# A change to a kernel

A Trainium2 kernel in raw Bass. Each change is traced through the code before it is run; then its result is given, and at the end why.

## The inputs

From the reference program:

~~~python
D_MODEL = 1024
BATCH = 1
SEQ = 1024
DEPTH = 1
ML_H = 4
ML_HD = D_MODEL // 8
ML_W = ML_H * ML_HD
ML_CONV = 4
ML_CHUNK = 64
ATT_H = 8
ATT_KV = 2
ATT_HD = 64
ATT_W = ATT_H * ATT_HD
WINDOW = 128
ATT_BLOCK = WINDOW
ROPE_THETA = 10000.0
MIX_W = ML_W + ATT_W
IN_COLS = 4 * ML_W + 2 * ML_H + ATT_W + 2 * ATT_KV * ATT_HD
D_FF = 2816
FFN_CONV = 3
N_MOD = 6
RMS_EPS = 1e-6
HEAD_DIM = 64
N_Q_HEADS = 8
N_KV_HEADS = 2
Q_PER_KV = N_Q_HEADS // N_KV_HEADS
ATTN_WIDTH = N_Q_HEADS * HEAD_DIM
KV_WIDTH = N_KV_HEADS * HEAD_DIM
ROPE_PAIRS = HEAD_DIM // 4
Q_BLOCK = 128
POOL_WINDOWS = (2, 4, 8, 16)
N_POOL_GROUPS = len(POOL_WINDOWS)
POOL_WIDTH = D_MODEL - ATTN_WIDTH
POOL_GROUP_DIM = POOL_WIDTH // N_POOL_GROUPS
MIX_WIDTH = ATTN_WIDTH + POOL_WIDTH
IN_WIDTH = ATTN_WIDTH + 2 * KV_WIDTH + POOL_WIDTH
D_FF_2 = ((8 * D_MODEL // 3 + 255) // 256) * 256
GRID_W = 64
EPS = 1e-6
_drawn_inputs = setup_inputs
def setup_inputs(seed=0):
    out = dict(first_inputs(seed))
    for name, value in second_inputs(seed + 1).items():
        if name != "x":
            out[name + "_2"] = value
    return out
def setup_inputs(seed=0):
    import zlib
    import numpy as np
    out = dict(_drawn_inputs(seed))
    spreads = {}
    factors = {'pre_mix_g': 3.751,
     'ml_conv_b': 8.0,
     'ml_i_b': 200.0,
     'ml_norm_g': 7.46,
     'attn_sinks': 8.0,
     'attn_norm_g': 4.042,
     'post_mix_g': 3.787,
     'pre_ffn_g': 2.773,
     'ffn_conv_b': 6.994,
     'post_ffn_g': 3.962,
     'norm1_g_2': 2.774,
     'q_norm_g_2': 8.0,
     'k_norm_g_2': 8.0,
     'pool_b_2': 6.442,
     'pool_scale_2': 3.127,
     'norm2_g_2': 7.709}
    for name, (base, spread) in spreads.items():
        noise = np.random.default_rng([zlib.crc32(name.encode()), seed]).standard_normal(out[name].shape)
        drawn = base * np.exp(spread * noise) if base else spread * noise
        out[name] = __import__('jax').numpy.asarray(drawn.astype(out[name].dtype))
    for name, factor in factors.items():
        out[name] = (out[name] * factor).astype(out[name].dtype)
    return out
~~~

## The kernel

This version passes the check below. Parts that the changes do not touch are left out, as marked.

~~~python
import math
from contextlib import ExitStack
import concourse.bass as bass
from concourse import mybir
F32 = mybir.dt.float32
F32R = mybir.dt.float32r
ALU = mybir.AluOpType
ACT = mybir.ActivationFunctionType
AX = mybir.AxisListType
P = 128
D = 1024
T = 1024
DK = D // P
NB = T // P
HALF = 512
FF = 2816
FT = FF // P
# ... lines 18 to 54 left out
    def half(self, mul=1, add=0):
        return At(self.off // 2, self.i, self.per // 2).val(mul, add)
# ... lines 57 to 79 left out
def block_kernel(nc, a, out):
    ctx = ExitStack()
    with ctx:
# ... lines 83 to 120 left out
        with nc.sbuf_tensor("chunk_work", [P, DK * T], F32) as chunk_work:
            pass
        hhi = sb("hhi", [P, DK, T], F32R)
        with nc.sbuf_tensor("lead_work", [P, DK * T], F32) as lead_work:
            pass
        hlo = sb("hlo", [P, DK, T], F32R)
# ... lines 127 to 226 left out
        def half(h):
            return slice(h * HALF, (h + 1) * HALF)
        def product_by_tiles(pe, acc, w, between, passed=None):
            s = w.off % RING
            pe.wait_ge(lo_done, w.val(add=1 + RAW))
            for k in range(DK):
# ... lines 233 to 242 left out
                elif passed:
# ... lines 244 to 321 left out
        class Norm:
# ... lines 323 to 338 left out
            def act_rstd(self, act, r):
                nc.scalar.activation(self.rstd[r], self.sums[r], ACT.Ln, bias=eps, scale=1.0 / D).then_inc(self.log_done, 1)
                act.wait_ge(self.log_done, r + 1)
                nc.scalar.activation(self.rstd[r], self.rstd[r], ACT.Exp, scale=-0.5).then_inc(self.rstd_done, 1)
            def act(self, act):
                last = self.rounds - 1
                if last == 1:
                    self.act_rstd(act, 0)
# ... lines 347 to 406 left out
        with nc.Block("setup") as block:
# ... lines 408 to 498 left out
            def _(act):
# ... lines 500 to 527 left out
                norm_mix.act_rstd(act, 0)
# ... lines 529 to 558 left out
        class HalfNorm:
            def __init__(self, name, src, gain, shift, full, y=None, y_gain=None, x_in=None, x_back=None,
# ... lines 561 to 567 left out
                self.added = [sem(f"{name}_squares_added{r}") for r in range(self.rounds)]
# ... lines 569 to 598 left out
            def square(self, act, r, k, h, src):
                tok = self.columns(r, k, h)
                if r == 1:
                    act.wait_ge(self.x_sum, h * DK + k + 1)
                if k >= 3 and not (r == 0 and k == DK - 1):
                    act.wait_ge(self.added[r], self.n_added(r, k - 2, h))
                nc.scalar.activation(cbuf[:, self.slot(r, k), tok], src[:, tok], ACT.Square).then_inc(self.squared[r], 1)
            def x_squares(self, act, h, ks):
                for k in ks:
                    self.square(act, 1, k, h, self.src[:, k, :])
            def add_squares(self, pool, r, h, ks):
                for k in ks:
# ... lines 611 to 613 left out
                    if k > 1:
                        pool.wait_ge(self.added[r], self.n_added(r, k - 1, h))
                    nc.gpsimd.tensor_tensor(total, total, cbuf[:, self.slot(r, k), tok], ALU.add).then_inc(self.added[r], 1)
            def pe_sums(self, pe, r, h):
                first = self.n_total(r)
                pe.wait_ge(self.added[r], self.n_added(r, first - 1, h))
# ... lines 620 to 627 left out
            def act_rstd(self, act, r, h):
                act.wait_ge(self.summed[r], h + 1)
                root = self.rstd(r, h)
                nc.scalar.activation(root, self.sums(r, h), ACT.Ln, bias=eps, scale=1.0 / D).then_inc(self.log_done, 1)
                self.logs += 1
                act.wait_ge(self.log_done, self.logs)
                nc.scalar.activation(root, root, ACT.Exp, scale=-0.5).then_inc(self.rstd_done[r], 1)
            def dve_y(self, dve, h, ks):
                tok, n0 = half(h), h * DK
                for k in ks:
                    if k == 0:
                        dve.wait_ge(self.rstd_done[0], h + 1)
                    if k < DK:
                        if k >= 2:
                            dve.wait_ge(self.x_sum, n0 + k - 1)
                        nc.vector.scalar_tensor_tensor(out=self.scaled_y[h][k % 2], in0=self.y[:, k, tok],
                                                       scalar=self.y_gain(k), in1=self.rstd(0, h), op0=ALU.mult,
                                                       op1=ALU.mult).then_inc(self.y_scaled, 1)
                    if k == 1 and h == 0:
                        dve.wait_ge(self.x_back, 16 * self.back_parts)
                    if k >= 1:
                        dve.wait_ge(self.y_scaled, n0 + k)
                        nc.vector.tensor_tensor(self.src[:, k - 1, tok], self.x_in[:, k - 1, tok],
                                                self.scaled_y[h][(k - 1) % 2], ALU.add).then_inc(self.x_sum, 1)
# ... lines 652 to 782 left out
        def in_sp(sp):
# ... lines 784 to 786 left out
            for t in range(4, N_IN + 4):
# ... lines 788 to 799 left out
                if t == N_IN - 1:
                    sp.wait_ge(rows_stored, 16)
                    sp.wait_ge(late_reduced, 6 - ADA_FIRST)
                    for c in range(0, NB, 2):
                        two = slice(c * P, (c + 2) * P)
                        sp.dma_start(row_bc[:, :, two], rows_dram[:, two].partition_broadcast(P))\
# ... lines 806 to 850 left out
        def in_act(act):
# ... lines 852 to 856 left out
            for t in range(N_IN):
# ... lines 858 to 880 left out
                elif kind == "conv":
                    if t < 10:
                        act.wait_ge(spilled[t % 4], 48 if t >= 8 else 32)
                    elif t < 12:
# ... lines 885 to 890 left out
                elif kind == "v":
# ... lines 892 to 916 left out
        def in_dve(dve):
# ... lines 918 to 964 left out
            for t in range(N_IN):
# ... lines 966 to 990 left out
                for m in late_at(t):
# ... lines 992 to 995 left out
                    elif seg >= 2:
# ... lines 997 to 1305 left out
        def attention(name, full, stage, ka, va, mix=None, following=None):
# ... lines 1307 to 1427 left out
            with nc.Block(name) as block:
# ... lines 1429 to 1492 left out
                def _(act):
# ... lines 1494 to 1511 left out
                    def body(n, more):
                        for e in range(per_n):
# ... lines 1514 to 1529 left out
                            elif gr is not None:
# ... lines 1531 to 1534 left out
                        elif not more:
# ... lines 1536 to 1774 left out
        class Mix:
            def __init__(self):
                self.squared, self.added, self.summed, self.log_done, self.rstd_done = (
# ... lines 1778 to 1794 left out
            def pool_add(self, pool, pair, h=0):
                total = self.square_of(h, 2 * pair)
                pool.wait_ge(self.squared, 4 * h + 2 * pair + 2)
                nc.gpsimd.tensor_tensor(total, total, self.square_of(h, 2 * pair + 1), ALU.add).then_inc(self.added, 1)
# ... lines 1799 to 1801 left out
            def pe_sum(self, pe, h):
                for pair in range(2):
                    pe.wait_ge(self.added, 2 * h + pair + 1)
# ... lines 1805 to 1910 left out
        class OutFirst(OutProjection):
            def take(self, act, t, h, acc):
                tok = slice(0, T) if t < 4 else half(h)
                self.norm.square(act, 0, t, h, acc)
                return nc.scalar.activation(y1[:, t, tok], acc[:, tok], ACT.Copy)
            def act(self, act):
# ... lines 1917 to 1933 left out
                norm.act_rstd(act, 0, 0)
                norm.x_squares(act, 0, range(0, 1))
                second(0)
                split(0)
                norm.x_squares(act, 0, range(1, 4))
                second(1)
                split(1)
                norm.x_squares(act, 0, range(4, DK))
                second(2)
                split(2)
                norm.act_rstd(act, 1, 0)
# ... lines 1945 to 1949 left out
                norm.act_rstd(act, 0, 1)
                norm.act_operands(act, 0, range(7, DK))
                norm.x_squares(act, 1, range(DK))
                norm.act_rstd(act, 1, 1)
                norm.act_operands(act, 1, range(DK))
            def dve(self, dve):
# ... lines 1956 to 1961 left out
                norm.dve_y(dve, 0, range(0, 4))
                split(0)
                norm.dve_y(dve, 0, range(4, 8))
                split(1)
                norm.dve_y(dve, 0, range(8, DK + 1))
# ... lines 1967 to 1970 left out
                norm.dve_y(dve, 1, range(DK + 1))
# ... lines 1972 to 1986 left out
        class SplitFeedForward:
            PAIRS = FT
            Q = FT // 2
# ... lines 1990 to 2001 left out
            COL1 = 1
            def __init__(self, name, base, y, lead, norm, gate_w, val_w, v0, down_w, finish):
                self.base, self.y, self.lead, self.norm, self.finish = base, y, lead, norm, finish
                self.gate_w, self.val_w, self.v0, self.down_w = gate_w, val_w, v0, down_w
                self.F = {x: sem(f"{name}_{x}") for x in (
                    "raw0", "raw1", "wsum", "whi", "wlo", "tsum", "thi", "tlo", "mm", "gate", "first", "copied", "summed", "hsum",
                    "stored", "tstored", "dload0", "dload1", "dsum", "dstored", "usum", "mixed", "unit0", "unit1", "unit2", "unit3", "hi", "lo", "mm2",
                    "taken", "added", "xadd", "x_in0", "x_in1", "x_in2", "x_in3")}
                self.hid_blocks = nc.dram_tensor(name + "_blocks", (7, self.Q, P, HALF), F32, kind="Internal").ap()
                self.down_sums = nc.dram_tensor(name + "_sums", (self.Q, P, HALF), F32, kind="Internal").ap()
                over_hi, over_lo = (v[:, :].rearrange("p (k t) -> p k t", t=T) for v in (chunk_work, lead_work))
                self.th, self.tl, self.x_in = sum_hi, sum_lo, over_hi
                self.sums = [ar(64, HALF), ar(66, HALF), ar(68, HALF), shared[:, 2048:2560]]
                self.hid = [over_hi[:, 2 * i:2 * i + 2, half(1)] for i in range(2)]
                at = ((base + 3) % RING) * D + HALF
                self.tb = [over_lo[:, i, half(1)] for i in range(3)] + [row_lo[:, at:at + HALF]]
                self.second = [over_lo[:, 4 + i, half(0)] for i in range(4)]
                self.rows3 = [[over_lo[:, i, half(0)] for i in range(3)],
                              [over_lo[:, 3, half(0)], over_lo[:, 3, half(1)], row_hi[:, at:at + HALF]]]
# ... lines 2021 to 2045 left out
            def summed(self, eng, n, what):
                at = {"u2": 0 if n else 1, "u4": 2, "c22": 3, "c21": 4, "product0": 5, "c12": 6,
                      "product1": 7 if n == self.PAIRS - 3 else 8}[what]
                eng.wait_ge(self.F["summed"], 7 * n + at)
            def added(self, eng, i, n):
                eng.wait_ge(self.F["added"], 4 * {1: 0, 3: 1, 4: 2, 5: 3, 6: 4}[i] + n + 1)
# ... lines 2052 to 2063 left out
            def m_free(self, eng, u):
                if u < 8:
                    eng.wait_ge(self.F["mm"], 7 * (self.PAIRS - 3) + (2, 3, 5, 6)[u // 2])
                else:
                    eng.wait_ge(self.F["mm2"], self.multiplied2(u - 8))
            def w_free(self, eng, u):
                if u < 7:
                    eng.wait_ge(self.F["mm"], 7 * (self.PAIRS - 3) + u + 1)
# ... lines 2072 to 2080 left out
            def row(self, n, col):
                return self.y[:, n, half(self.COL1 if col == 1 else 1 - self.COL1)]
# ... lines 2083 to 2089 left out
            def store_hidden(self, sp, q):
                F = self.F
                if q == 0:
                    sp.wait_ge(F["first"], 2)
                else:
                    self.summed(sp, 2 * q - 1, "product1")
                he, ho = self.hid
                one, two = self.COL1, 1 - self.COL1
                for i, v in ((0, he[:, one, :]), (1, ho[:, one, :]), (2, ho[:, two, :])):
                    sp.dma_start(self.hid_blocks[i, q], v).then_inc(F["stored"], 16)
            def store_hidden_sums(self, sp, q):
                F = self.F
                sp.wait_ge(F["hsum"], 4 * q + 4)
                for i, v in enumerate(self.tb):
                    sp.dma_start(self.hid_blocks[3 + i, q], v).then_inc(F["tstored"], 16)
# ... lines 2105 to 2119 left out
            def load_unit(self, sp, u):
# ... lines 2121 to 2129 left out
                sp.dma_start(shared[:, s * HALF:(s + 1) * HALF], self.hid_blocks[block, q]).then_inc(F["unit" + str(s)], 16)
            def sp(self, sp):
# ... lines 2132 to 2137 left out
                for j in range(2, self.PAIRS):
                    if j + 2 < self.PAIRS:
# ... lines 2140 to 2142 left out
                    if j % 2 == 0:
                        self.store_hidden(sp, j // 2 - 1)
                        self.store_hidden_sums(sp, j // 2 - 1)
                sp.wait_ge(F["wlo"], 7 * (self.PAIRS - 2))
                sp.wait_ge(F["stored"], 48 * (self.Q - 1))
                for u in range(self.UNITS):
                    if u == 9:
                        self.store_hidden(sp, self.Q - 1)
                    elif u == self.Q - 1:
                        sp.wait_ge(F["stored"], 48 * self.Q)
                    elif u == self.Q + 1:
                        self.store_hidden_sums(sp, self.Q - 1)
                    elif u == 2 * self.Q:
# ... lines 2156 to 2158 left out
                    if turn == 0 and 0 <= q < self.Q:
                        if q == 0:
                            sp.wait_ge(F["mm"], 7 * (self.PAIRS - 3) + 1)
# ... lines 2162 to 2164 left out
                    if u in self.X_UNITS:
                        if u == self.X_UNITS[0]:
                            sp.wait_ge(F["mm"], 7 * (self.PAIRS - 2))
# ... lines 2168 to 2175 left out
            def pe_pair(self, pe, j):
                F, n = self.F, j - 2
                for e in range(7):
# ... lines 2179 to 2185 left out
                    elif e == 1 and n >= 2:
                        self.summed(pe, n - 2, "u4")
                    elif e == 2:
# ... lines 2189 to 2192 left out
                    elif e == 3:
                        self.copied(pe, n, "c1")
                    elif e == 4:
                        self.summed(pe, n, "u2")
                    elif e == 5:
                        self.copied(pe, n, "c7")
                    elif e == 6 and n >= 2:
# ... lines 2200 to 2211 left out
            def pe_unit(self, pe, u):
# ... lines 2213 to 2215 left out
                if q == 0 and i in (0, 2):
                    self.c11_out(pe, self.PAIRS - 4 + i // 2)
                    self.summed(pe, self.PAIRS - 4 + i // 2, "c12")
                fresh = q == 0 and i != 1
                for n in range(4):
                    if q == 0:
                        if i in (1, 4):
                            pe.wait_ge(F["taken"], n + (1 if i == 1 else 5))
                        elif i > 2:
                            self.added(pe, {3: 1, 5: 3, 6: 4}[i], n)
# ... lines 2226 to 2235 left out
            def pe_last_units(self, pe):
                F, a, b = self.F, self.UNITS - 2, self.UNITS - 1
                pe.wait_ge(F["lo"], 2 * b + 2)
                for n in range(4):
                    if n == 3 and self.finish:
                        self.added(pe, 6, 0)
# ... lines 2242 to 2244 left out
            def pe(self, pe):
# ... lines 2246 to 2248 left out
                for j in range(2, self.PAIRS):
                    self.pe_pair(pe, j)
                self.pe_units(pe)
            def pe_units(self, pe):
                for u in range(self.UNITS - 2):
                    self.pe_unit(pe, u)
                    b = u - 6 * self.Q - 4
                    if b == 0:
                        self.added(pe, 5, 3)
# ... lines 2258 to 2260 left out
                    elif b == NB // 2:
                        self.finish.pe_right(pe)
                self.pe_last_units(pe)
                for n in range(1, 4):
                    self.added(pe, 6, n)
# ... lines 2266 to 2308 left out
            def act(self, act):
                F, last = self.F, self.PAIRS - 1
# ... lines 2311 to 2324 left out
                for j in range(2, self.PAIRS):
# ... lines 2326 to 2337 left out
                    else:
                        self.summed(act, n - 2, "product1")
# ... lines 2340 to 2363 left out
            def dve_first(self, dve, p):
# ... lines 2365 to 2367 left out
                nc.vector.tensor_tensor(self.hid[p], acc, g, ALU.mult).then_inc(self.F["first"], 1)
            def dve_product(self, dve, j, h):
# ... lines 2370 to 2375 left out
                else:
                    if j % 2 == 0:
                        dve.wait_ge(F["stored"], 48 * (j // 2))
                    self.copied(dve, n, "g2")
                    self.summed(dve, n, "c22")
                nc.vector.tensor_tensor(self.hid[j % 2][:, h, :], self.gate_of(j)[:, half(h)], self.val_of(j)[:, half(h)],
# ... lines 2382 to 2387 left out
                nc.vector.tensor_tensor(g, g, self.bank(j, 3), ALU.add).then_inc(F["summed"], 1)
# ... lines 2389 to 2403 left out
            def dve_ended(self, dve, i):
                F = self.F
                if i in (None, 0, 2):
                    return
                if i == 1:
                    dve.wait_ge(F["x_in0"], 64)
                for n in range(4):
                    dve.wait_ge(F["mm2"], self.ended(i, n))
                    up_n, down_n = self.out_bank(up, n), self.out_bank(down, n)
                    c11, c12, c21, c22 = self.row(n, 1), self.row(n, 0), self.row(4 + n, 1), self.row(4 + n, 0)
                    if i == 1:
                        nc.vector.tensor_tensor(c11, self.x_in[:, n, half(1)], up_n, ALU.add).then_inc(F["added"], 1)
                    elif i == 3:
                        dve.wait_ge(F["taken"], n + 1)
                        nc.vector.tensor_tensor(c12, c12, up_n, ALU.add).then_inc(F["added"], 1)
                    elif i == 4:
                        self.added(dve, 3, n)
                        nc.vector.tensor_tensor(c22, c12, down_n, ALU.add)
                        dve.wait_ge(F["xadd"], n + 1)
                        nc.vector.tensor_tensor(c21, c21, down_n, ALU.add).then_inc(F["added"], 1)
                        self.added(dve, 4, n)
                        nc.vector.tensor_tensor(c21, c21, c12, ALU.add).then_inc(F["mixed"], 1)
                    elif i == 5:
                        nc.vector.tensor_tensor(c12, c12, up_n, ALU.add)
                        dve.wait_ge(F["xadd"], 4 + n + 1)
                        nc.vector.tensor_tensor(c22, c22, up_n, ALU.add).then_inc(F["added"], 1)
                    else:
                        dve.wait_ge(F["xadd"], 8 + n + 1)
                        nc.vector.tensor_tensor(c12, c12, down_n, ALU.add).then_inc(F["added"], 1)
            def dve(self, dve):
                F, last = self.F, self.PAIRS - 1
# ... lines 2435 to 2445 left out
                for j in range(2, self.PAIRS):
# ... lines 2447 to 2459 left out
                    nc.vector.tensor_tensor(v[:, half(0)], g[:, half(1)], self.bank(j, 1), ALU.add).then_inc(F["summed"], 1)
# ... lines 2461 to 2466 left out
                    nc.vector.tensor_tensor(g[:, half(1)], g[:, half(1)], self.bank(j, 1), ALU.add).then_inc(F["summed"], 1)
                    self.summed(dve, n, "u4")
                    self.copied(dve, n, "c7")
                    nc.vector.tensor_tensor(v[:, half(1)], v[:, half(1)], g[:, half(1)], ALU.add).then_inc(F["summed"], 1)
                    ahead(4)
                    dve.wait_ge(F["mm"], 7 * n + 6)
                    nc.vector.tensor_tensor(v[:, half(0)], v[:, half(0)], self.bank(j, 2), ALU.add).then_inc(F["summed"], 1)
# ... lines 2474 to 2478 left out
                for u in range(7, self.UNITS):
                    self.dve_ended(dve, self.ends_at(u))
                    self.dve_unit_sum(dve, u + 1)
                    self.dve_unit(dve, u)
                self.dve_ended(dve, 6)
# ... lines 2484 to 2507 left out
            def pool_hidden(self, pool, q):
                F, (he, ho) = self.F, self.hid
                if q == 0:
                    pool.wait_ge(F["first"], 2)
                else:
                    self.summed(pool, 2 * q - 1, "product1")
                    pool.wait_ge(F["tstored"], 64 * q)
                t1, t2, t3, t4 = self.tb
                b11, b12, b21, b22 = he[:, self.COL1, :], he[:, 1 - self.COL1, :], ho[:, self.COL1, :], ho[:, 1 - self.COL1, :]
# ... lines 2517 to 2520 left out
            def pool_down(self, pool, q):
                F, (a11, a21, a22) = self.F, self.rows3[q % 2]
                pool.wait_ge(F["dload" + str(q % 2)], 48 * (q // 2 + 1))
                self.pool_link(pool, "dsum", 2 * q + 1, nc.gpsimd.tensor_tensor(a22, a21, a22, ALU.add))
                nc.gpsimd.tensor_tensor(a22, a22, a11, ALU.subtract).then_inc(F["dsum"], 1)
            def pool(self, pool):
# ... lines 2527 to 2531 left out
                for j in range(2, self.PAIRS):
                    if j + 1 < self.PAIRS:
                        self.pool_weights(pool, j + 1)
                    if j % 2 == 0:
                        self.pool_hidden(pool, j // 2 - 1)
                self.pool_down(pool, 0)
                self.pool_hidden(pool, self.Q - 1)
                for q in range(1, self.Q):
                    self.pool_down(pool, q)
                for part, ready in ((1, None), (2, 4), (3, 5)):
                    at, h = self.X_PARTS[part]
                    pool.wait_ge(F["x_in" + str(part)], 64)
                    for n in range(4):
                        if ready:
                            self.added(pool, ready, n)
                        else:
                            pool.wait_ge(F["taken"], 4 + n + 1)
                        r = self.row(at + n, h)
                        nc.gpsimd.tensor_tensor(r, r, self.x_in[:, at + n, half(h)], ALU.add).then_inc(F["xadd"], 1)
        band_park = nc.dram_tensor("band_park", (P, 2, 2 * P), F32, kind="Internal").ap()
        class ConvFeedForward(SplitFeedForward):
            COL1 = 0
            TAIL = ("x_in", "tap0", "step0", "conv0", "tap", "step", "conv", "gelu", "prod", "band")
            def __init__(self, name, *args):
                super().__init__(name, *args)
                self.F.update({x: sem(f"{name}_{x}") for x in self.TAIL})
                at = ((self.base + 3) % RING) * D + HALF
# ... lines 2559 to 2565 stand in the diff
            def tapped(self, eng, n, what):
                eng.wait_ge(self.F["tap"], 5 * n + {"g0": 1, "edge": 2, "v1": 3, "v0": 4, "g1": 5}[what])
            def convolved(self, eng, n, what):
                eng.wait_ge(self.F["conv"], 4 * n + {"g0": 1, "v1": 2, "v0": 3, "g1": 4}[what])
            def copied(self, eng, n, what):
                eng.wait_ge(self.F["copied"], 2 * n + {"c1": 1, "c7": 2}[what])
            def summed(self, eng, n, what):
                if what == "product1":
                    eng.wait_ge(self.F["prod"], 2 * n + 2)
                else:
                    eng.wait_ge(self.F["summed"], 5 * n + {"u2": 1, "u4": 2, "c22": 3, "c21": 4, "c12": 5}[what])
            def classical_out(self, pe, p, t):
                pe.wait_ge(self.F["conv0"], 2 * p + t + 1)
            def c11_out(self, pe, n):
                self.convolved(pe, n, "g0")
            def classical(self, p, t):
                return quad[2 * p + t][:, :], (self.val_of if t else self.gate_of)(p)
# ... lines 2583 to 2588 stand in the diff
                sp.dma_start(band_park, bandR[:, :, :].bitcast(F32)).then_inc(F["band"], 16)
                sp.wait_ge(F["band"], 16)
                self.load_pair(sp, 2)
                self.norm.park(sp)
                sp.wait_ge(lo_done, self.base + 4 + RAW)
                self.load_pair(sp, 3)
                for j in range(2, self.PAIRS):
                    if j + 2 < self.PAIRS:
                        sp.wait_ge(F["wlo"], 7 * (j - 2) + 6)
                        sp.wait_ge(F["wsum"], 4 * (j - 2) + 4)
                        self.load_pair(sp, j + 2)
                    if j % 2 == 0:
                        self.store_hidden(sp, j // 2 - 1)
                        self.store_hidden_sums(sp, j // 2 - 1)
# ... lines 2603 to 2614 stand in the diff
                    q, turn = divmod(u - 3, 3)
                    if turn == 0 and 0 <= q < self.Q:
# ... lines 2617 to 2623 stand in the diff
                    if 3 * self.Q < u <= 3 * self.Q + 16:
                        k, h = (u - 3 * self.Q - 1) % 8, (u - 3 * self.Q - 1) // 8
                        sp.dma_start(x_back[:, k, half(h)], x_park[:, k, half(h)]).then_inc(x_back2, 16)
                    if u == 60:
                        for t in range(2):
                            load(sp, At(T_IN2 + t), tile_source(At(T_IN2 + t)))
                for t in range(2, 4):
                    load(sp, At(T_IN2 + t), tile_source(At(T_IN2 + t)))
                sp.wait_ge(F["mm2"], self.ended(6, 3))
                sp.wait_ge(F["lo"], 2 * self.UNITS)
                sp.dma_start(bandR[:, :, :].bitcast(F32), band_park).then_inc(F["band"], 16)
                self.tail.park(sp)
# ... lines 2636 to 2642 stand in the diff
                self.tail.pe_sums(pe, 1, 0)
            def act_taps(self, act, p):
                act.wait_ge(self.norm.scaled, 2 * DK)
                for t in range(2):
                    multiplied(act, At(self.base + 2 * p + t))
                    src, c = self.classical(p, t)
                    nc.scalar.activation(c, src, ACT.Identity, scale=self.col("ffn_conv_w2", p, FT * t),
                                         bias=self.col("ffn_conv_b", p, FT * t)).then_inc(self.F["tap0"], 1)
            def act_first_gelu(self, act, p):
                act.wait_ge(self.F["conv0"], 2 * p + 1)
                c = self.gate_of(p)
                nc.scalar.activation(c, c, ACT.Gelu_apprx_tanh).then_inc(self.F["gate"], 1)
            def act_tap(self, act, j, what, src):
                off = FT if what[0] == "v" else 0
                nc.scalar.activation(self.conv_out(j, what), src, ACT.Identity, scale=self.col("ffn_conv_w2", j, off),
                                     bias=self.col("ffn_conv_b", j, off)).then_inc(self.F["tap"], 1)
            def act_gelu(self, act, j, h):
                self.convolved(act, j - 2, "g" + str(h))
                c = self.conv_gate[h]
                nc.scalar.activation(c, c, ACT.Gelu_apprx_tanh).then_inc(self.F["gelu"], 1)
            def act(self, act):
                F, last = self.F, self.PAIRS - 1
                self.lead.act(act)
# ... lines 2666 to 2680 left out
                for j in range(2, self.PAIRS):
# ... lines 2682 to 2701 left out
                    act.wait_ge(F["mm"], 7 * n + 3)
                    nc.scalar.activation(self.val_of(j)[:, half(1)], self.bank(j, 2), ACT.Copy).then_inc(F["copied"], 1)
                    ahead(2)
                    if n:
                        self.act_gelu(act, j - 1, 1)
                    act.wait_ge(F["mm"], 7 * n + 4)
                    if n:
                        act.wait_ge(F["prod"], 2 * (n - 1) + 1)
                    self.act_tap(act, j, "g0", self.bank(j, 0))
                    nc.scalar.activation(self.gate_of(j)[:, HALF - 2:HALF], self.bank(j, 0)[:, HALF - 2:HALF], ACT.Copy)\
                      .then_inc(F["tap"], 1)
                    ahead(3)
                    self.act_gelu(act, j, 0)
                    for e in range(4, 7):
                        ahead(e)
                    act.wait_ge(F["hsum"], 4 * (j // 2))
                    act.wait_ge(F["stored"], 48 * (j // 2))
                    self.summed(act, n, "c22")
                    self.act_tap(act, j, "v1", self.val_of(j)[:, half(1)])
                    self.summed(act, n, "c21")
                    self.act_tap(act, j, "v0", self.val_of(j)[:, half(0)])
                self.summed(act, last - 2, "c12")
                act.wait_ge(F["prod"], 2 * (last - 3) + 2)
# ... lines 2725 to 2745 stand in the diff
                tail.act_rstd(act, 1, 0)
                tail.act_operands(act, 0, range(0, 4))
                for k in range(4, DK):
                    tail.square(act, 0, k, 1, self.y[:, k, :])
                tail.act_operands(act, 0, range(4, DK))
                tail.act_rstd(act, 0, 1)
                self.act_split(act, 2)
                tail.x_squares(act, 1, range(2))
                self.act_split(act, 3)
                tail.x_squares(act, 1, range(2, DK))
                tail.act_rstd(act, 1, 1)
                tail.act_operands(act, 1, range(DK))
            def act_split(self, act, t):
                act.wait_ge(self.F["mm2"], self.multiplied2(self.UNITS - 7 + 2 * t + 1) if t < 2 else self.ended(6, 3))
                split_hi(act, At(T_IN2 + t))
            def dve_taps(self, dve, p, t):
                F, i = self.F, 2 * p + t
                src, c = self.classical(p, t)
                dve.wait_ge(F["tap0"], i + 1)
                nc.vector.scalar_tensor_tensor(out=c[:, 1:T], in0=src[:, 0:T - 1], scalar=self.col("ffn_conv_w01", p, (2 + t) * FT),
                                               in1=c[:, 1:T], op0=ALU.mult, op1=ALU.add).then_inc(F["step0"], 1)
                dve.wait_ge(F["step0"], i + 1)
                nc.vector.scalar_tensor_tensor(out=c[:, 2:T], in0=src[:, 0:T - 2], scalar=self.col("ffn_conv_w01", p, t * FT),
                                               in1=c[:, 2:T], op0=ALU.mult, op1=ALU.add).then_inc(F["conv0"], 1)
            def dve_first(self, dve, p):
# ... lines 2771 to 2774 left out
                nc.vector.tensor_tensor(self.hid[p], v, g, ALU.mult).then_inc(self.F["first"], 1)
# ... lines 2776 to 2803 left out
                nc.vector.tensor_tensor(g, g, self.bank(j, 3), ALU.add).then_inc(F["summed"], 1)
                self.dve_conv(dve, j, "v1", self.val_of(j))
            def dve(self, dve):
                F, last = self.F, self.PAIRS - 1
# ... lines 2808 to 2822 left out
                for j in range(2, self.PAIRS):
# ... lines 2824 to 2832 left out
                        self.dve_tail_block(dve, j - 1)
                    ahead(0)
                    dve.wait_ge(F["mm"], 7 * n + 2)
                    self.copied(dve, n, "c1")
                    nc.vector.tensor_tensor(v[:, half(0)], g[:, half(1)], self.bank(j, 1), ALU.add).then_inc(F["summed"], 1)
                    if n:
                        self.dve_conv(dve, j - 1, "v0", self.val_of(j - 1))
                    ahead(1)
                    if n:
                        self.dve_conv(dve, j - 1, "g1", self.gate_of(j - 1))
                    ahead(2)
                    ahead(3)
                    self.dve_conv(dve, j, "g0", self.bank(j, 0))
                    dve.wait_ge(F["mm"], 7 * n + 5)
                    nc.vector.tensor_tensor(g[:, half(1)], g[:, half(1)], self.bank(j, 1), ALU.add).then_inc(F["summed"], 1)
                    self.summed(dve, n, "u4")
                    self.copied(dve, n, "c7")
                    nc.vector.tensor_tensor(v[:, half(1)], v[:, half(1)], g[:, half(1)], ALU.add).then_inc(F["summed"], 1)
                    ahead(4)
                    dve.wait_ge(F["mm"], 7 * n + 6)
                    nc.vector.tensor_tensor(v[:, half(0)], v[:, half(0)], self.bank(j, 2), ALU.add).then_inc(F["summed"], 1)
                    ahead(5)
                    ahead(6)
# ... lines 2856 to 2871 stand in the diff
                tail.dve_y(dve, 1, range(3, 6))
                split_lo(dve, At(T_IN2 + 3))
                tail.dve_y(dve, 1, range(6, DK + 1))
                tail.dve_operands(dve, 1, range(DK + 1))
            def dve_ended(self, dve, i):
                F = self.F
                if i in (None, 0, 2):
                    return
                for n in range(4):
                    dve.wait_ge(F["mm2"], self.ended(i, n))
                    up_n, down_n = self.out_bank(up, n), self.out_bank(down, n)
                    c11, c12, c21, c22 = self.row(n, 1), self.row(n, 0), self.row(4 + n, 1), self.row(4 + n, 0)
                    if i == 1:
                        nc.vector.tensor_copy(c11, up_n).then_inc(F["added"], 1)
                    elif i == 3:
                        dve.wait_ge(F["taken"], n + 1)
                        nc.vector.tensor_tensor(c12, c12, up_n, ALU.add).then_inc(F["added"], 1)
                    elif i == 4:
                        self.added(dve, 3, n)
                        nc.vector.tensor_tensor(c22, c12, down_n, ALU.add)
                        dve.wait_ge(F["taken"], 4 + n + 1)
                        nc.vector.tensor_tensor(c21, c21, down_n, ALU.add).then_inc(F["added"], 1)
                        self.added(dve, 4, n)
                        nc.vector.tensor_tensor(c21, c21, c12, ALU.add).then_inc(F["mixed"], 1)
                    elif i == 5:
                        nc.vector.tensor_tensor(c12, c12, up_n, ALU.add)
                        nc.vector.tensor_tensor(c22, c22, up_n, ALU.add).then_inc(F["added"], 1)
                    else:
                        self.added(dve, 5, n)
                        nc.vector.tensor_tensor(c12, c12, down_n, ALU.add).then_inc(F["added"], 1)
            def pool_products(self, pool, j):
                F, n = self.F, j - 2
                for h in range(2):
                    pool.wait_ge(F["gelu"], 2 * n + h + 1)
                    self.convolved(pool, n, "v" + str(h))
                    o = self.hid[j % 2][:, h, :]
                    nc.gpsimd.tensor_tensor(o, o, self.conv_gate[h], ALU.mult).then_inc(F["prod"], 1)
            def pool(self, pool):
                F, tail = self.F, self.tail
                self.lead.pool(pool)
                self.pool_weights(pool, 2)
                for k in range(4):
                    self.pool_operands(pool, k)
                for j in range(2, self.PAIRS):
                    if j + 1 < self.PAIRS:
                        self.pool_weights(pool, j + 1)
                    if j > 2:
# ... lines 2919 to 2928 stand in the diff
                tail.add_squares(pool, 0, 1, range(1, 7))
                tail.add_squares(pool, 1, 1, range(1, 6))
        x_back = hhi[:, :, :].bitcast(F32)
        x_back2 = sem("x_back2")
        norm1_2 = HalfNorm("norm1_2", xt, lambda k: par_col("norm1_g_2", k), None, 0, y=xt, y_gain=lambda k: coef_col(3, k),
                           x_in=x_back, x_back=x_back2,
                           scaled_y=[[b[i][:, half(1)] for i in range(2)] for b in (up, down)], back_parts=16)
        ffn1 = ConvFeedForward("ffn1", T_FF, xt, w_out, norm_ffn, a["w_up"], a["w_up"], FF, a["w_down"], None)
        ffn1.tail = norm1_2
        pool_u = ar(0, 4, T)
        PADT = T + 16
        edges = sb("pool_edges", [P, 64])
        pool_base = 48 * 256
        padded = [arena[:, pool_base + PADT * i:pool_base + PADT * (i + 1)] for i in range(5)]
        pool_wt = gateF[:, :, :].rearrange("p a b -> p (a b)").rearrange("p (g d) -> p g d", g=4)
        ends = small[:, 0:16]
        edge_t = edges[:, :]
        class Pooling:
            def __init__(self):
                self.loaded, self.given, self.step, self.mean = (
                    sem("pool_" + x) for x in ("in", "given", "steps", "means"))
                self.product_done, self.biased, self.steps = sem("pool_out"), sem("pool_bias"), 0
            def sp(self, sp):
# ... lines 2952 to 2962 left out
            def sums(self, pool, g, n):
                one, two = padded[4], padded[g]
# ... lines 2965 to 2967 left out
                cur, nxt, span = padded[g], one, PADT
                for lv in range(g + 1):
# ... lines 2970 to 2972 left out
                    cur, nxt = nxt, (two if nxt is one else one)
# ... lines 2974 to 3000 left out
            def product(self, pe, g):
                if g == 0:
                    pe.wait_ge(self.mean, 4)
                elif g == 1:
# ... lines 3005 to 3019 left out
        tables, squared, summed, logs, roots, normed, turned, stepped, q_hi, q_lo, passed = (
            sem("rope2_" + x) for x in ("tables", "squares", "sums", "logs", "rstd", "normed", "rotated", "steps",
                                        "hi", "lo", "passed"))
# ... lines 3023 to 3275 left out
        class OutSecond(OutProjection):
            def act(self, act):
# ... lines 3278 to 3280 left out
                def squares(t, h):
                    if t < 4:
                        act.wait_ge(up_free, self.u0 + t + 3)
                    elif h == 0:
# ... lines 3285 to 3287 left out
                    norm.square(act, 0, t, h, xt[:, t, :])
# ... lines 3289 to 3298 left out
                norm.act_rstd(act, 0, 0)
# ... lines 3300 to 3310 left out
                norm.act_rstd(act, 0, 1)
# ... lines 3312 to 3362 left out
        class Output:
            EARLY, LATE = range(NB // 2, NB), range(NB // 2)
            def __init__(self):
                self.turned, self.copied, self.stored = sem("out_turned"), sem("out_copied"), sem("out_stored")
# ... lines 3367 to 3370 left out
            def last_bank(self, odd):
                return down[0][:, half(odd)][:, 0:256].rearrange("p (a c) -> p a c", a=2)
            def last_rows(self, odd):
                return rows[:, odd:NB // 2:2, 384:512]
# ... lines 3375 to 3419 left out
            def sp(self, sp):
                for i, b in enumerate(self.EARLY):
                    sp.wait_ge(self.copied, i + 1)
                    sp.dma_start(out_v[b], rows[:, b, :]).then_inc(self.stored, 16)
                for i, b in enumerate(self.LATE):
                    sp.wait_ge(self.right_copied, i + 1)
                    sp.dma_start(out_v[b][:, half(1)], rows[:, b, half(1)]).then_inc(self.stored, 16)
                for i, b in enumerate(self.LATE):
                    sp.wait_ge(self.dve_left if i % 2 else self.act_left, 3)
                    sp.dma_start(out_v[b][:, half(0)], rows[:, b, half(0)]).then_inc(self.stored, 16)
                sp.wait_ge(self.stored, 16 * (NB + NB // 2))
# ... lines 3431 to 3436 left out
def position_tables():
# ... lines 3438 to 3442 left out
    one = _np.tile(ang1, (4, 1))
# ... lines 3444 to 3446 left out
    two = _np.tile(_np.concatenate([row, row, col, col]), (2, 1))
    rope = _np.stack([_np.cos(one), _np.sin(one), _np.cos(two), _np.sin(two)], axis=1).astype(f)
# ... lines 3449 to 3468 left out
~~~

## The check

Each version is built for the chip and then run in the instruction-level simulator with its race detector on. The run must end, and the outputs must be finite and agree with the reference within bounds. A version can fail by a data race, a semaphore race, a deadlock, NaN or inf, wrong values, a read of memory that it has not written, or a refusal by the build. The simulator fills memory that was never written with NaN and refuses most reads of bytes that still belong to an earlier tile.

## Change 1, to the kernel above

~~~diff
--- before.py
+++ after.py
@@ -2559,7 +2559,7 @@
                 over_lo = lead_work[:, :].rearrange("p (k t) -> p k t", t=T)
                 self.conv_gate = [over_lo[:, 3, half(1)], row_hi[:, at:at + HALF]]
                 self.rows3 = [[over_lo[:, i, half(0)] for i in range(3)],
-                              [over_lo[:, 3, half(0)], over_lo[:, 4, half(1)], over_lo[:, 5, half(1)]]]
+                              [over_lo[:, i, half(0)] for i in range(3, 6)]]
                 self.tail = None
             def col(self, nm, j, off=0):
                 return par[:, PAR[nm] + off + j:PAR[nm] + off + j + 1]
@@ -2583,6 +2583,12 @@
             def conv_out(self, j, what):
                 t, h = what[0] == "v", int(what[1])
                 return self.hid[j % 2][:, h, :] if t else self.conv_gate[h]
+            def store_last_hidden(self, sp, odd):
+                q, (he, ho) = self.Q - 1, self.hid
+                self.summed(sp, 2 * q - 2 + odd, "product1")
+                one, two = self.COL1, 1 - self.COL1
+                for i, v in (((1, ho[:, one, :]), (2, ho[:, two, :])) if odd else ((0, he[:, one, :]),)):
+                    sp.dma_start(self.hid_blocks[i, q], v).then_inc(self.F["stored"], 16)
             def sp(self, sp):
                 F = self.F
                 self.lead.sp(sp)
@@ -2603,12 +2609,16 @@
                 sp.wait_ge(F["wlo"], 7 * (self.PAIRS - 2))
                 sp.wait_ge(F["stored"], 48 * (self.Q - 1))
                 for u in range(self.UNITS):
-                    if u == 9:
-                        self.store_hidden(sp, self.Q - 1)
+                    if u == 7:
+                        self.store_last_hidden(sp, 0)
                     elif u == self.Q - 1:
+                        sp.wait_ge(F["stored"], 48 * (self.Q - 1) + 16)
+                    elif u == 15:
+                        self.store_last_hidden(sp, 1)
+                    elif u == 18:
+                        self.store_hidden_sums(sp, self.Q - 1)
+                    elif u == 2 * self.Q - 1:
                         sp.wait_ge(F["stored"], 48 * self.Q)
-                    elif u == self.Q + 1:
-                        self.store_hidden_sums(sp, self.Q - 1)
                     elif u == 2 * self.Q:
                         sp.wait_ge(F["tstored"], 64 * self.Q)
                     self.load_unit(sp, u)
@@ -2617,7 +2627,7 @@
                         if q == 0:
                             sp.wait_ge(F["mm"], 7 * (self.PAIRS - 3) + 1)
                         elif q == 1:
-                            sp.wait_ge(F["mm"], 7 * (self.PAIRS - 2))
+                            sp.wait_ge(F["mm"], 7 * (self.PAIRS - 3) + 4)
                         self.load_down_rows(sp, q)
                     if turn == 0 and 0 < q <= self.Q:
                         self.store_down_sums(sp, q - 1)
@@ -2636,7 +2646,7 @@
             def pe_units(self, pe):
                 for u in range(self.UNITS - 2):
                     self.pe_unit(pe, u)
-                    if u == 6 * self.Q + 4:
+                    if u == 6 * self.Q + 2:
                         self.added(pe, 5, 3)
                         self.tail.pe_sums(pe, 0, 0)
                 self.pe_last_units(pe)
@@ -2725,21 +2735,22 @@
                 self.act_tap(act, last, "g1", self.gate_of(last)[:, half(1)])
                 self.act_gelu(act, last, 1)
                 nc.scalar.preload_act_table_set(LN_EXP)
+                tail = self.tail
                 for u in range(7, self.UNITS):
                     self.act_ended(act, self.ends_at(u))
                     self.act_unit(act, u)
-                tail = self.tail
-                for k in range(DK):
-                    if k < 4:
-                        self.added(act, 1, k)
-                    else:
-                        act.wait_ge(F["mixed"], k - 3)
-                    tail.square(act, 0, k, 0, self.y[:, k, :])
-                tail.act_rstd(act, 0, 0)
+                    if 58 <= u < 58 + DK:
+                        k = u - 58
+                        if k < 4:
+                            self.added(act, 1, k)
+                        else:
+                            act.wait_ge(F["mixed"], k - 3)
+                        tail.square(act, 0, k, 0, self.y[:, k, :])
+                    elif u == 73:
+                        tail.act_rstd(act, 0, 0)
                 self.act_split(act, 0)
-                tail.x_squares(act, 0, range(4))
+                tail.x_squares(act, 0, range(DK))
                 self.act_split(act, 1)
-                tail.x_squares(act, 0, range(4, DK))
                 for k in range(4):
                     self.added(act, 6, k)
                     tail.square(act, 0, k, 1, self.y[:, k, :])
@@ -2856,16 +2867,17 @@
                 self.dve_tail_block(dve, last)
                 self.dve_conv(dve, last, "v0", self.val_of(last))
                 self.dve_conv(dve, last, "g1", self.gate_of(last))
+                tail = self.tail
                 for u in range(7, self.UNITS):
                     self.dve_ended(dve, self.ends_at(u))
                     self.dve_unit_sum(dve, u + 1)
                     self.dve_unit(dve, u)
-                tail = self.tail
+                    if u >= 74:
+                        tail.dve_y(dve, 0, (u - 74,))
+                tail.dve_y(dve, 0, range(3, DK + 1))
+                self.dve_ended(dve, 6)
                 split_lo(dve, At(T_IN2))
-                tail.dve_y(dve, 0, range(0, 6))
                 split_lo(dve, At(T_IN2 + 1))
-                tail.dve_y(dve, 0, range(6, DK + 1))
-                self.dve_ended(dve, 6)
                 tail.dve_operands(dve, 0, range(DK + 1))
                 tail.dve_y(dve, 1, range(0, 3))
                 split_lo(dve, At(T_IN2 + 2))
@@ -2919,10 +2931,12 @@
                         self.pool_products(pool, j - 1)
                     if j % 2 == 0:
                         self.pool_hidden(pool, j // 2 - 1)
+                self.pool_down(pool, 0)
+                self.pool_down(pool, 1)
                 self.pool_products(pool, self.PAIRS - 1)
-                self.pool_down(pool, 0)
+                self.pool_down(pool, 2)
                 self.pool_hidden(pool, self.Q - 1)
-                for q in range(1, self.Q):
+                for q in range(3, self.Q):
                     self.pool_down(pool, q)
                 tail.add_squares(pool, 0, 0, range(1, 7))
                 tail.add_squares(pool, 1, 0, range(1, 6))
~~~

### Trace

1. The diff in order.
- `rows3[1]` becomes `over_lo` rows 3, 4, 5 of `half(0)`. It was row 3 `half(0)` and rows 4, 5 `half(1)`.
- New `store_last_hidden`, one block for even, two for odd.
- SP: stores at u = 7, 15 and 18; waits on `stored` at u = 10 and 21.
- SP: the wait before `load_down_rows(1)` falls from `mm` 7*20 to 7*19+4.
- PE: first tail sums after unit 68, formerly 70.
- Act: squares at u = 58..65, `act_rstd` at u = 73, all eight x squares between splits 0 and 1.
- DVE: `dve_y` k = 0, 1, 2 at u = 74, 75, 76; then k = 3..8, `dve_ended(6)`, two `split_lo`.
- Pool: `pool_down(0)` and `(1)` before the last products, `(2)` after them, the rest after `pool_hidden(10)`.

2. Sizes. FT = 22, so PAIRS = 22 and Q = 11. Seven products of 11 units give 77 units; this matches `UNITS-2` next to `6*Q+4` = 70. The UNITS line is left out.

3. Is `over_lo` 4, 5 `half(0)` free at `mm` 137? `m_free` ties the summed operands to counts 2, 3, 5, 6 of a pair, so products 0, 3 and 6 read plain quadrants. Act copies bank 0 as c1, PE waits `copied(pe, n, "c1")` at e = 3, and "g0" is tapped from bank 0 at `7 * n + 4`. Bank 0 therefore ends as the first-half output: e = 0 uses k 0..3 and e = 3 uses k 4..7, both in `half(0)`. For n = 19, count 134 frees rows 0..3 and 137 frees rows 4..7. The new constant fits the new rows; the old rows 4, 5 `half(1)` belonged to e = 6 and needed 140.

4. Those rows also are `self.second[0]` and `[1]`. When is `second` filled? Its loader is left out. The combining in `dve_ended` shows the order: i = 0, 1 make c11, i = 2 reaches only c21, and i = 3 reaches c12, c21 and c22, so it uses the sum that `pool_down` makes (a21 + a22 - a11). Weights added from two pieces belong to i = 4, 5, 6, from u = 44. The last odd row set is q = 9, loaded at u = 3*9+3 = 30 and stored at u = 33. Its sum is read back for unit 42. The uses do not overlap in SP's order; the completion wait itself is in an unprinted line.

5. Does the lost `mm` 140 wait expose `x_back` DMAs into `hhi` (u = 34..49)? At u = 15 SP waits `prod` 2*19+2 = 40. That product needs gelu of "g1", which act taps after `summed(act, last - 2, "c12")`, the result of the pair's last bank work. Thus SP follows e = 6 well before u = 34.

6. Last hidden stores. q = 10: odd = 0 waits `prod` 2*18+2 = 38, which is j = 20 in `hid[0]`; odd = 1 waits 40, j = 21 in `hid[1]`. With COL1 = 0, blocks 0, 1, 2 are the same views as in `store_hidden`. `stored` was awaited at 480 before the loop; 496 at u = 10 can only be the single new store's full 16, since no other is in flight. At u = 21 the wait is 528 with both odd stores needed. Unit 10 needs block 0 and unit 21 needs block 1 if blocks follow the product order of step 4. The DMA rule in the Trainium skill, that only the full increment means landed data, is met.
The later sum store at u = 18 waits `hsum` 44, and u = 22 waits `tstored` 704. `x_back` reaches `hid` memory at u = 42, after these.

7. Can SP and Pool lock? Pool finishes `pool_products(20)` and then needs `dload0` 48: SP at u = 3, `mm` 134. `pool_down(1)` needs SP at u = 6, `mm` 137. Do these PE products need `pool_products(21)`? Act's "g0" for n = 19 waits `prod` 37, which is pair 20. So no. SP at u = 6 stores sum 0, which Pool has made. SP at u = 7 needs `prod` 38, already before `pool_down(0)`. u = 9 loads rows for q = 2 and stores sum 1. Pool then makes products 21, `pool_down(2)`, and `pool_hidden(10)`, which waits `tstored` 640 from the pair loop. u = 12 needs sum 2, u = 15 needs `prod` 40, u = 18 needs `hsum` 44: each precedes Pool's wait for rows 3 (u = 12) or later rows, except sums 3 and 4, which SP needs at u = 15 and 18 after loading rows 3 at u = 12 and rows 4 at u = 15. No cycle.

8. Act squares. k = 0..3 need `added` of i = 1, long past. k = 4 at u = 62 waits `mixed` 1, from i = 4, whose last unit is 54. DVE can reach that end with at most hi of the units act has finished by then, as the square follows `act_unit(62)`. k = 3 at u = 61 waits Pool's `added`; Pool reaches it after rows q = 10, loaded at u = 33.
Is `cbuf` live under units? Its layout is left out. Earlier PE stopped at 70 for these squares while units 71..76 were already split, so the ring buffers held live units then too; squares beside live units are not new.

9. PE after unit 68 waits `added(pe, 5, 3)`. i = 5 ends at unit 65, and DVE can run ahead to unit 73, so it reaches that end. `pe_sums` needs squares finished at act u = 65. Act unit 73 needs unit 66 multiplied, which precedes the stop. Act at u = 73 waits `summed[0]`, and PE can supply it; nothing there needs hi of 74 if DVE ends i = 5 by u = 74. The `ends_at` line is left out.

10. `dve_y` at u = 74 waits `rstd_done[0]` 1, from act u = 73, not from anything after. u = 75 waits `x_back2` 256 = 16 parts of 16, all issued by u = 49. It writes `up` `half(1)`, free after i = 5, while i = 6 uses `down`. It rewrites `xt` `half(0)` (c11, c21), which i = 4 finished; `dve_ended(6)` writes c12 in `half(1)`. The k sequence 0, 1, 2, 3..8 is whole, with `y_scaled` and `x_sum` counts unchanged. In-place overwrites follow all squares, because rstd depends on them.

11. Tail. Act's eight x squares need `x_sum` 8, given before DVE's `dve_ended(6)`. Square k = 7 needs Pool's add 5, the last of `range(1, 6)`. `act_split(1)` then waits on PE and on SP's load of its tile. `added(act, 6, k)` comes from `dve_ended(6)`, ahead of both `split_lo`; hi of both tiles comes from act without waiting for that. Act overwrites r = 0 squares with r = 1 ones only after `summed[0]`. No cycle.

12. Weighing. No fault is shown. The riskiest new access is the q = 1 row load over the k 4..7 operand, and `7 * (self.PAIRS - 3) + 4` closes it. The remainder of doubt lies in the unprinted `second`, `cbuf` and `ends_at` lines. The version is expected to pass.

Verdict before the run: it passes the check (chance of passing: 82 in 100).

### Result

The version passed the check. It also gave the right result on a Trainium2 chip.

## Why change 1 passed

A near version failed with a data race:

~~~text
RaceCondition: Single-core race (core 0)
WRITE(lead_work) without proper synchronization with prior op READ(hlo) which is PE instruction #4150, but this WRITE is only synchronized with PE instructions through #4136. The current op is SDMA packets on HWDGE queue of SP (qSPDynamicHW) engines 0,1,2,3,4,5,6,7,8,9,10,11,12,13,14,15 (#258 on engine 0).
Prior Instruction I-13174 :  PE Matmult out=[dt.float32@ps3_set+512:[[1024, 128], [1, 512]]] in=[dt.float32r@hlo_set+4608:[[8192, 128], [1, 512]], dt.float32r@whi_set+1024:[[4096, 128], [1, 128]]] start_tensor_calc=False stop_tensor_calc=False tile_size=(128, 128) tile_position=(0, 0) 
[cut]
~~~

From that version to this one:

~~~diff
--- before.py
+++ after.py
@@ -2560,5 +2560,5 @@
                 self.conv_gate = [over_lo[:, 3, half(1)], row_hi[:, at:at + HALF]]
                 self.rows3 = [[over_lo[:, i, half(0)] for i in range(3)],
-                              [over_lo[:, 3, half(0)], over_lo[:, 4, half(1)], over_lo[:, 5, half(1)]]]
+                              [over_lo[:, i, half(0)] for i in range(3, 6)]]
                 self.tail = None
             def col(self, nm, j, off=0):
@@ -2627,4 +2627,6 @@
                         if q == 0:
                             sp.wait_ge(F["mm"], 7 * (self.PAIRS - 3) + 1)
+                        elif q == 1:
+                            sp.wait_ge(F["mm"], 7 * (self.PAIRS - 3) + 4)
                         self.load_down_rows(sp, q)
                     if turn == 0 and 0 < q <= self.Q:
~~~

The tightest place is the second down-row load, issued while PE may still be on the last pair. `load_down_rows(sp, 1)` now writes `over_lo` rows 3 to 5 of `half(0)`. By the reading of products that fits the printed waits, product 0 of the pair reads rows 0 to 3 there and product 3 reads rows 4 to 7. The line `sp.wait_ge(F["mm"], 7 * (self.PAIRS - 3) + 4)` waits for 7*19+4 = 137, the end of product 3.

The near version kept `over_lo[:, 4, half(1)]` and `over_lo[:, 5, half(1)]` and had no wait of its own at q == 1. Its message names a read at `hlo_set+4608` = 4*1024+512, the start of row 4 in `half(1)`, under a DMA write to `lead_work`. The output `ps3_set+512` suits the pair's last product, which DVE takes from `self.bank(j, 3)`. That read needs 140; PE #4150 lay past #4136, the last ordered one. The original pairing was the same old rows with 140. This version moves the rows and the threshold together. New rows without the wait: not run. The rule, that a write needs to be synchronized past the last read, comes from the message.

The trace in hindsight. Step 3 decided it: it assigned rows 4 and 5 `half(1)` to the last product (140) and the new rows to product 3 (137), and the near version's address, 4608, agrees with the first half of that. That assignment was inferred, since the operand choice and the c1 copy are left out. Steps 4, 8 and 9 named doubts over the loader of `second`, the `cbuf` layout and `ends_at`; the pass settles them for the simulator's run, and the right result on the chip is separate evidence. These counts of steps 5 to 7 and 9 to 11 recount correctly: `stored` 480, 496, 528; `prod` 38, 40; `tstored` 704; `x_back2` 256; PE stop after unit 68.

To carry over. When a DMA destination inside a live matmul operand is moved or its semaphore threshold lowered, find for each destination row and half the last product that reads it, and check that the count waited for includes that product.
